# A change to a kernel

A Trainium2 kernel in raw Bass. Each change is traced through the code before it is run; then its result is given, and at the end why.

## The inputs

From the reference program:

~~~python
D_MODEL = 1024
BATCH = 1
SEQ = 256
DEPTH = 2
HEAD_DIM = 64
ROPE_THETA = 500000.0
ROPE_DIM = HEAD_DIM // 4
NORM_EPS = 1e-6
Q_BLOCK = 128
NEG = -1e30
D_FF = 4 * D_MODEL
A_HEADS = 4
A_NOPE = HEAD_DIM - ROPE_DIM
A_VDIM = HEAD_DIM
A_KV_RANK = 128
IDX_HEADS = 4
IDX_DIM = 32
IDX_ROPE = IDX_DIM // 4
DSA_TOPK = 256
B_WIDTH = 256
S5_GROUP = 16
S5_GROUPS = B_WIDTH // S5_GROUP
S5_STATE = 64
S5_DT_MIN = 1e-3
S5_DT_MAX = 1e-1
C_HEADS = 8
C_KV_HEADS = 2
C_GROUP = C_HEADS // C_KV_HEADS
CMP_BLOCK = 32
CMP_STRIDE = 16
SEL_BLOCK = 64
SEL_TOPN = 16
SEL_FORCE = 1e9
WINDOW = 512
D_MIX = A_HEADS * A_VDIM + B_WIDTH + C_HEADS * HEAD_DIM
IN_SIZES = (
    A_HEADS * HEAD_DIM,
    A_KV_RANK,
    ROPE_DIM,
    IDX_HEADS * IDX_DIM,
    IDX_DIM,
    IDX_HEADS,
    B_WIDTH,
    C_HEADS * HEAD_DIM,
    6 * C_KV_HEADS * HEAD_DIM,
    3 * C_HEADS,
)
N_IN = sum(IN_SIZES)
kernel_name = "hybrid_dsa_s5_nsa_parallel_heads"
~~~

The reference program's inputs, by name, type and shape:

~~~text
x: float32 [1, 256, 1024]
positions: int32 [1, 256]
ln1_g: float32 [2, 1024]
w_in: float32 [2, 1024, 2124]
kv_norm_g: float32 [2, 128]
w_uk: float32 [2, 128, 4, 48]
w_uv: float32 [2, 128, 4, 64]
s5_lambda_re: float32 [2, 16, 64]
s5_lambda_im: float32 [2, 16, 64]
s5_log_step: float32 [2, 16]
s5_b_re: float32 [2, 16, 64, 16]
s5_b_im: float32 [2, 16, 64, 16]
s5_c_re: float32 [2, 16, 16, 64]
s5_c_im: float32 [2, 16, 16, 64]
s5_d: float32 [2, 16, 16]
s5_glu_w: float32 [2, 256, 256]
s5_glu_b: float32 [2, 256]
cmp_pos_k: float32 [2, 32, 64]
cmp_pos_v: float32 [2, 32, 64]
cmp_k_w1: float32 [2, 2048, 64]
cmp_k_w2: float32 [2, 64, 64]
cmp_v_w1: float32 [2, 2048, 64]
cmp_v_w2: float32 [2, 64, 64]
gain_a: float32 [2, 256]
gain_b: float32 [2, 256]
gain_c: float32 [2, 512]
w_out: float32 [2, 1024, 1024]
ln2_g: float32 [2, 1024]
w_up: float32 [2, 1024, 4096]
w_down: float32 [2, 4096, 1024]
final_g: float32 [1024]
~~~

## The kernel

This version passes the check below. Parts that the changes do not touch are left out, as marked.

~~~python
from contextlib import ExitStack
import numpy as np
import concourse.bass as bass
from concourse import mybir
F32 = mybir.dt.float32
F32R = mybir.dt.float32r
I32 = mybir.dt.int32
ALU = mybir.AluOpType
ACT = mybir.ActivationFunctionType
AX = mybir.AxisListType
PART = 128
D_MODEL = 1024
SEQ = 256
DEPTH = 2
TT = SEQ // PART
KB = D_MODEL // PART
D_FF = 4 * D_MODEL
EPS = 1e-6
NEG = -1e30
HD = 64
# ... lines 21 to 44 left out
O_KS = O_VC + C_KV * HD
O_VS = O_KS + C_KV * HD
O_KW = O_VS + C_KV * HD
O_VW = O_KW + C_KV * HD
O_GT = O_VW + C_KV * HD
N_IN = O_GT + 3 * C_HEADS
RING = 4
PIECE = 1024
TILES = [(O_CQ - 512, 512), (0, O_CQ - 512), (O_CQ, 512), (O_KC, 512), (O_KC + 512, N_IN - O_KC - 512)]
P_IN = 4 * len(TILES)
P_OUT = 8
CHUNK = 512
CHUNKS = D_FF // CHUNK
PIECES = P_IN + P_OUT + 8 * CHUNKS
P_UP0 = P_IN + P_OUT
assert PIECES % RING == 0 and DEPTH == 2
TWO_LOADS = (P_IN + 1, P_IN + 2, P_IN + 4, P_IN + 5)
def up_at(c):
    return P_UP0 + (8 * c - 4 if c else 0)
def down_at(c):
    return P_UP0 + min(8 * c + 8, 8 * CHUNKS - 4)
def landed(n):
    return 16 * sum(2 if i in TWO_LOADS else 1 for i in range(n % RING, n + 1, RING))
def width(n):
    return 2 * TILES[n // 4][1] if n < P_IN else PIECE
N_B, N_PARAMS = 2, 8
PI2 = 2 * float(np.pi)
C1 = 6.28125
C2 = float(np.float32(0.0019350051879882812))
C3 = PI2 - C1 - C2
MAGIC = 1.5 * 2.0 ** 23
GELU_A = float(np.sqrt(2 / np.pi))
class Signal:
    def __init__(self, sem, per, seed=0):
        self.sem, self.per, self.seed, self.made = sem, per, seed, 0
    def by(self, ins, n=1):
        ins.then_inc(self.sem, n)
        self.made += n
        return ins
    def at(self, layer, k):
        return layer * self.per + (self.seed + k)
class Steps:
    def __init__(self, eng, sem):
        self.eng, self.sem, self.n = eng, sem, 0
# ... lines 89 to 95 left out
def trunk(nc, x_in, positions, ln1_g, w_in, kv_norm_g, w_uk, w_uv, s5_lambda_re, s5_lambda_im,
# ... lines 97 to 100 left out
    with ctx:
        def sb(name, shape, dt=F32):
            return ctx.enter_context(nc.sbuf_tensor(name, shape, dt))
        def sig(name, per, seed=0):
            return Signal(ctx.enter_context(nc.semaphore(name)), per, seed)
        with ExitStack() as split:
            h_hi, h_lo, z_hi, z_lo = (split.enter_context(nc.sbuf_tensor(name, shape, F32R)) for name, shape in (
                ("h_hi", [PART, KB, SEQ]), ("h_lo", [PART, KB, SEQ]),
# ... lines 109 to 124 left out
        x = sb("x", [PART, TT, D_MODEL])
        raw = sb("raw", [PART, RING, PIECE])
        w_hi = sb("w_hi", [PART, RING, PIECE], F32R)
        w_lo = sb("w_lo", [PART, RING, PIECE], F32R)
# ... lines 129 to 134 left out
        inv = sb("inv", [PART, 2])
# ... lines 136 to 155 left out
        g1, g2, gm = (vcol[:, :, a:a + KB] for a in (0, 24, 40))
# ... lines 157 to 187 left out
        r2 = sb("r2", [PART, TT])
        rkv = sb("rkv", [PART, TT])
        rg = sb("rg", [PART, 6])
        stat = sb("stat", [PART, 16])
# ... lines 192 to 212 left out
        fg = tab_zone[:, 0:D_MODEL]
# ... lines 214 to 231 left out
        pb = [ctx.enter_context(nc.psum_tensor(f"pb{i}", [PART, 512], F32)) for i in range(8)]
        x_loaded = [sig(f"x_loaded{b}", 0) for b in range(4)]
        pos_loaded = sig("pos_loaded", 0)
        consts = sig("consts", 0)
        ident_made, freq_set, zeros = sig("ident_made", 0), sig("freq_set", 0), sig("zeros", 0)
        first0, params0, cmp0 = sig("first0", 0), sig("params0", 0), sig("cmp0", 0)
        first, params = sig("first", 0), sig("params", 0)
        rows_a, rows_b, step_row, step_put = sig("rows_a", 0), sig("rows_b", 0), sig("step_row", 0), sig("step_put", 0)
        vec_ps, vec_sb = sig("vec_ps", 0), sig("vec_sb", 0)
        raw_in = [sig(f"raw_in{i}", landed(PIECES - RING + i)) for i in range(RING)]
        hi_made = sig("hi_made", PIECES)
        lo_made = sig("lo_made", PIECES, RING)
        used = sig("used", PIECES, RING)
        x_new = sig("x_new", 16, 3)
# ... lines 246 to 253 stand in the diff
        craw_in = [sig(f"craw_in{i}", 0) for i in range(DEPTH)]
        step_s5 = sig("step_s5", 1)
        lrs_s5 = sig("lrs_s5", 1)
        mag_s5 = sig("mag_s5", 1)
        ang_rope = sig("ang_rope", 0)
        trig_rope = sig("trig_rope", 0)
        fg_in = sig("fg_in", 0)
        trig_s5 = sig("trig_s5", 1)
        den_s5 = sig("den_s5", 1)
        rden_s5 = sig("rden_s5", 1)
        ct_ps = sig("ct_ps", 1)
        ct_sb = sig("ct_sb", 1)
# ... lines 266 to 321 left out
        pv_done = sig("pv_done", UNITS)
        y_open, y_ps = sig("y_open", 2), sig("y_ps", 1)
        yt_in = sig("yt_in", 16 * 4)
        yk_ps = sig("yk_ps", 1)
        yk_sb = sig("yk_sb", 1)
        yk_half = sig("yk_half", 1)
        y_sq = sig("y_sq", 1)
        y_in = sig("y_in", 1)
        y_th = sig("y_th", 1)
        y_g = sig("y_g", 1)
        glu_ps = sig("glu_ps", 1)
        glu_th = sig("glu_th", 1)
# ... lines 334 to 346 stand in the diff
        tail_r = sig("tail_r", 0)
        fin_x = sig("fin_x", 0)
        stored = sig("stored", 0)
        v_steps = ctx.enter_context(nc.semaphore("v_steps"))
        a_steps = ctx.enter_context(nc.semaphore("a_steps"))
        p_steps = ctx.enter_context(nc.semaphore("p_steps"))
        pairs = [("C", br, b) for br in range(2) for b in range(4)] + [("A", 0, b) for b in range(2)]
        C_PAIRS = C_HEADS
        HI_OUT = (1, 3, 5, 6)
        def load_b(eng, lyr, s):
            for i, bsrc in enumerate((s5_b_re, s5_b_im)):
                eng.dma_start(braw[:, i], bsrc[lyr].rearrange("(j g) p h -> (g p) j h", g=2)).then_inc(s.sem, 16)
        def load_c(eng, lyr):
            for i, csrc in enumerate((s5_c_re, s5_c_im)):
# ... lines 361 to 376 left out
                eng.dma_start(tk[16 * s:16 * s + 16, :, s:CQ, :].rearrange("p g s o -> p g (s o)"),
                              rk_hbm[lyr][:, :, 0:PART - 16 * s]).then_inc(tk_in[lyr].sem, 16)
        def load_params(eng, lyr, s, parts=("rows", "k", "v")):
            loads = []
            def ld(dst, src):
                loads.append(eng.dma_start(dst, src).then_inc(s.sem, 16))
            if "rows" in parts:
                ld(ukv[:, 0:192], w_uk[lyr].rearrange("r h n -> r (h n)"))
                ld(ukv[:, 192:448], w_uv[lyr].rearrange("r h n -> r (h n)"))
                ld(glw[:], s5_glu_w[lyr].rearrange("(k p) n -> p k n", p=PART))
            for i, (a, b) in enumerate(((cmp_k_w1, cmp_k_w2), (cmp_v_w1, cmp_v_w2))):
                if "kv"[i] in parts:
# ... lines 389 to 396 stand in the diff
        def s5_loaded(occ):
            return (first.sem if occ else first0.sem), 16 * N_B
        def xT_rows(k, stage):
            bank = (0, 1, 2, 3)[k // 2] if stage == 0 else (4, 7, 2, 3)[k // 2]
            return pb[bank][:, (k % 2) * SEQ:(k % 2 + 1) * SEQ]
        def out_rows(k):
            src = {0: pb[4], 1: yg, 2: pb[5], 3: pb[6]}[k // 2]
            return src[:, (k % 2) * SEQ:(k % 2 + 1) * SEQ]
        ctx.enter_context(nc.allow_non_contiguous_dma(reason="vectors of parameters, one element a partition"))
        RK_BANK = (7, 0)
        block = ctx.enter_context(nc.Block())
        @block.sync
        def _(sp):
# ... lines 410 to 415 left out
            def first_pieces(lyr, before):
                c0, w = TILES[0]
                for q in range(RING):
# ... lines 419 to 434 left out
            for L in range(DEPTH):
                def piece(n, dst, src):
                    sp.wait_ge(lo_made.sem, lo_made.at(L, n + 1 - RING))
                    raw_in[n % RING].by(sp.dma_start(dst, src), 16)
                w_l = w_in[L].rearrange("(k p) n -> p k n", p=PART)
                n = RING
                for c0, w in TILES[1:]:
                    for q in range(4):
                        piece(n, raw[:, n % RING, 0:2 * w].rearrange("p (k n) -> p k n", k=2),
# ... lines 444 to 446 left out
                wo_c = w_out[L, D_MODEL - C_HEADS * HD:D_MODEL].rearrange("(g j d) n -> d g j n", g=C_KV, d=HD)
                for half, _, qs, _ in OUT:
                    for q in qs:
                        dst = raw[:, n % RING, :].rearrange("p (k n) -> p k n", k=2)
                        if q < 2:
                            piece(n, dst, wo_l[:, 2 * q:2 * q + 2, half * 512:half * 512 + 512])
                        else:
                            for g in range(C_KV):
                                piece(n, dst[HD * g:HD * g + HD], wo_c[:, g, 2 * q - 4:2 * q - 2, half * 512:half * 512 + 512])
# ... lines 456 to 468 left out
                def up(c):
                    for q in range(4):
                        k = UP_ORDER[2 * q] if c == 0 else 2 * q
# ... lines 472 to 477 left out
                for c in range(1, CHUNKS):
                    up(c)
                    down(c - 1)
                    if L == DEPTH - 1 and c == 1:
                        sp.dma_start(fg, final_g.rearrange("(o d) -> o d", o=1).to_broadcast([PART, D_MODEL])).then_inc(fg_in.sem, 16)
                down(CHUNKS - 1)
                if L < DEPTH - 1:
                    first_pieces(L + 1, lambda q: sp.wait_ge(lo_made.sem, lo_made.at(L, PIECES + q + 1 - RING)))
# ... lines 486 to 490 left out
        def _(pool):
# ... lines 492 to 566 left out
            def prep_powers(occ):
# ... lines 568 to 575 left out
                for n in (1, 2, 4):
# ... lines 577 to 579 left out
                    if occ == 0 and n == 2:
                        rstd(0, 1, r1[:], stat[:, 0:2], D_MODEL)
# ... lines 582 to 593 left out
            def prep_outputs(occ):
# ... lines 595 to 604 left out
                if occ == 0:
                    rstd(0, 2, rkv[:], stat[:, 2:4], A_RANK)
# ... lines 607 to 617 left out
            def rstd(L, k, o, ss, n, scale=1.0):
                pool.wait_ge(sq_sum.sem, sq_sum.at(L, k))
                w = o.shape[1]
                mean = pst[:, 4 * (k - 1):4 * (k - 1) + w]
                ts(mean, ss, scale / n, EPS, ALU.mult, ALU.add)
                r_made.by(pool.tensor_tensor(o, mean, half_neg[:, 0:w], ALU.pow))
# ... lines 624 to 642 left out
            for L in range(DEPTH):
# ... lines 644 to 650 left out
                if L:
                    rstd(L, 2, rkv[:], stat[:, 2:4], A_RANK)
# ... lines 653 to 655 left out
                def lo_out(n):
                    pool.wait_ge(lo_made.sem, lo_made.at(L, n))
                    pool.wait_ge(hi_made.sem, hi_made.at(L, n + 1))
                    lo_made.by(pool.tensor_tensor(w_lo[:, n % RING, :], raw[:, n % RING, :],
                                                  w_hi[:, n % RING, :].bitcast(F32), ALU.subtract))
                for p in range(UNITS):
# ... lines 662 to 664 left out
                    for m in range(2):
                        i = 2 * (p % 2) + m
                        for t, (a, b) in enumerate(((0, PART), (PART, 384))):
# ... lines 668 to 672 left out
                    if p in HI_OUT:
                        lo_out(20 + HI_OUT.index(p))
                    if p == 5:
                        pool.wait_ge(a_flag.sem, a_flag.at(L, 1))
                        select(abias[:, 0:PART], [[-1, PART]], ALU.is_ge, NEG, 0, 1)
                        abias_sb.by(pool.affine_select(out=abias[:, 256:384], in_=abias[:, 256:384], compare_op=ALU.is_ge,
                                                       fill=NEG, base=0, pattern=[[-1, PART]], channel_multiplier=1))
                def add_squares(o, i):
                    return pool.tensor_tensor(o_sq[:, o], o_sq[:, o], o_sq[:, i], ALU.add)
                pool.wait_ge(osq.sem, osq.at(L, 1))
                step(add_squares(2, 3), False)
                pool.wait_ge(osq.sem, osq.at(L, 3))
                step(add_squares(slice(4, 6), slice(6, 8)))
# ... lines 686 to 694 stand in the diff
                    load_b(pool, L + 1, first)
                    load_params(pool, L + 1, params)
                    prep(L + 1)
                    prep_powers(L + 1)
                    prep_rest(L + 1)
                    prep_near(L + 1)
                    prep_outputs(L + 1)
                    pool.wait_ge(prep_r.sem, prep_r.at(L + 1, 1))
                    prep_far(L + 1)
                if L < DEPTH - 1:
                    rstd(L + 1, 1, r1[:], stat[:, 0:2], D_MODEL)
            for t in range(TT):
# ... lines 707 to 709 left out
                ts(mean, mean, 1.0 / D_MODEL, EPS, ALU.mult, ALU.add)
                pool.tensor_tensor(r1[:, t:t + 1], mean, half_neg[:, 0:1], ALU.pow).then_inc(tail_r.sem, 1)
        @block.scalar
        def _(act):
# ... lines 714 to 722 left out
            def h_parts(L, stage, gains, ks=range(KB)):
                for k in ks:
                    act.wait_ge(xT_ps.sem, xT_ps.at(L, (4 if stage == 2 else 0) + k // 2 + 1))
                    h_hi_made.by(act.activation(h_hi[:, k, :], xT_rows(k, stage),
                                                ACT.Copy, scale=gains[:, k:k + 1]))
            def hi(L, n):
                act.wait_ge(raw_in[n % RING].sem, raw_in[n % RING].at(L, landed(n)))
                act.wait_ge(used.sem, used.at(L, n + 1 - RING))
                hi_made.by(act.activation(w_hi[:, n % RING, 0:width(n)], raw[:, n % RING, 0:width(n)], ACT.Copy))
            def sums(L, c, s):
                for t in range(TT):
                    m = act.activation(projf[:, 0:D_MODEL], x[:, t, :], ACT.Square, accum_out=stat[:, c + t:c + t + 1])
# ... lines 735 to 737 left out
            for b in range(4):
                cols = slice(b * SEQ, (b + 1) * SEQ)
# ... lines 740 to 744 left out
            def vectors(i, src, a, b):
                act.wait_ge(vec_ps.sem, i)
                vec_sb.by(act.activation(vcol[:, :, a:b], src[:, 0:DEPTH * (b - a)].rearrange("p (l n) -> p l n", l=DEPTH),
                                         ACT.Copy))
            vectors(1, pb[6], 0, 40)
            act.wait_ge(vec_sb.sem, 1)
            for L in range(DEPTH):
# ... lines 752 to 764 left out
                def c_table(lyr, bank):
                    act.wait_ge(ct_ps.sem, ct_ps.at(lyr, 1))
                    for g in range(2):
                        for i in range(2):
                            m = act.activation(
                                ct[64 * g:64 * g + 64, lyr, i].rearrange("p (a j) h -> p a j h", a=2),
                                pb[bank][64 * g:64 * g + 64, i * SEQ:(i + 1) * SEQ]
                                .rearrange("p (a j g h) -> p g a j h", a=2, j=4, g=2)[:, g], ACT.Copy, scale=1.0 - 2 * i)
# ... lines 773 to 775 left out
                if L == 0:
# ... lines 777 to 780 left out
                    sums(0, 0, sq_sum.by)
# ... lines 782 to 784 left out
                if L:
                    sums(L, 0, sq_sum.by)
# ... lines 787 to 790 left out
                def tile_out(i):
                    c0, w = TILES[i]
                    act.wait_ge(used.sem, used.at(L, 4 * i + 4))
                    for t in range(TT):
                        src = pb[4 + 2 * (i % 2) + t][:, 0:w]
                        dst = proj[:, t, c0:c0 + w]
                        if c0 == O_CQ:
                            src = src.rearrange("p (g j d) -> p g j d", g=2, d=HD)
                            dst = dst.rearrange("p (j g d) -> p g j d", g=2, d=HD)
                        m = act.activation(dst, src, ACT.Copy, scale=r1[:, t:t + 1])
# ... lines 801 to 805 left out
                act.wait_ge(r_made.sem, r_made.at(L, 1))
# ... lines 807 to 813 left out
                step(act.activation(iqT, pb[3][:, 0:SEQ], ACT.Copy), False)
                ix_sb.by(act.activation(ikT, pb[3][:, SEQ:2 * SEQ], ACT.Copy))
                tile_out(1)
                act.wait_ge(tile_sb.sem, tile_sb.at(L, 2))
                for t in range(TT):
                    m = act.activation(cn[:, t, :], proj[:, t, O_CKV:O_CKV + A_RANK], ACT.Square,
                                       accum_out=stat[:, 2 + t:3 + t])
                    if t < TT - 1:
                        step(m, False)
                sq_sum.by(m)
# ... lines 824 to 829 left out
                uc_sb.by(act.activation(up_.rearrange("p l (s h) -> p l s h", s=CQ),
                                        uc.rearrange("p s (l h) -> p l s h", l=4), ACT.Copy))
# ... lines 832 to 834 left out
                def u_turned():
                    act.wait_ge(u_ps.sem, u_ps.at(L, 1))
                    u_sb.by(act.activation(uu[:].rearrange("p (q l) c -> p l q c", l=4),
                                           pb[0][:].rearrange("p (l q c) -> p l q c", l=4, q=4), ACT.Copy))
                def s5_tables():
                    act.wait_ge(sw_ps.sem, sw_ps.at(L, 1))
                    for i, b in enumerate((1, 2, 3, 0)):
                        m = act.activation(w1_zone[:, i * 512:(i + 1) * 512], pb[b][:], ACT.Copy)
# ... lines 843 to 845 left out
                def q_copy():
                    act.wait_ge(tile_sb.sem, tile_sb.at(L, 3))
                    act.wait_ge(sw_ps.sem, sw_ps.at(L, 1))
                    q_copied.by(act.activation(cqr, proj[:, :, O_CQ:O_CQ + 512], ACT.Copy))
                def q_turned():
                    for i in range(2):
                        act.wait_ge(q_ps.sem, q_ps.at(L, i + 1))
                        q_sb.by(act.activation(cqrT[:, 2 * i:2 * i + 2, :].rearrange("p a b -> p (a b)"), pb[i][:], ACT.Copy))
                def cq_turned(i):
                    act.wait_ge(cq_ps.sem, cq_ps.at(L, i + 1))
                    cq_sb.by(act.activation(cqT[:, 2 * i:2 * i + 2, :].rearrange("p a b -> p (a b)"), pb[6][:], ACT.Copy))
                def k_turned(br):
                    act.wait_ge(k_ps.sem, k_ps.at(L, br + 1))
                    k_sb.by(act.activation(kT[:, br], pb[(3, 4)[br]][:, 0:SEQ], ACT.Copy))
                def kvc_turned():
                    act.wait_ge(kvc_ps.sem, kvc_ps.at(L, 1))
                    for kv in range(2):
                        for g in range(2):
                            for par in range(2):
                                m = act.activation(
                                    kvc[64 * par:64 * par + 64, kv, g, :],
                                    pb[6][64 * g:64 * g + 64, kv * SEQ + par:(kv + 1) * SEQ:2], ACT.Copy)
# ... lines 868 to 870 left out
                    kvc_sb.by(act.activation(kvc[:, :, C_KV, 0:16], posT[:, L], ACT.Copy))
                def latent():
                    act.wait_ge(r_made.sem, r_made.at(L, 2))
                    for t in range(TT):
                        m = act.activation(cn[:, t, :], proj[:, t, O_CKV:O_CKV + A_RANK], ACT.Copy, scale=rkv[:, t:t + 1])
# ... lines 876 to 878 left out
                def latent_turned():
                    act.wait_ge(cT_ps.sem, cT_ps.at(L, 1))
                    cT_sb.by(act.activation(cT, pb[3][:, 0:SEQ], ACT.Copy, scale=kvg[:, L]))
                def a_values():
                    for t in range(TT):
                        act.wait_ge(kv_ps.sem, kv_ps.at(L, t + 1))
                        step(act.activation(ak[:, t, :, ROT:HD], pb[2 + t][:, 0:192].rearrange("p (h n) -> p h n", h=4),
                                            ACT.Copy), False)
                        kv_sb.by(act.activation(av[:, t], pb[2 + t][:, 192:448].rearrange("p (h d) -> p h d", d=HD), ACT.Copy))
                def ak_turned():
                    act.wait_ge(ak_ps.sem, ak_ps.at(L, 1))
                    ak_sb.by(act.activation(akT.rearrange("p a b -> p (a b)"), pb[3][:], ACT.Copy))
                def aq_turned():
                    act.wait_ge(aq_ps.sem, aq_ps.at(L, 1))
                    aq_sb.by(act.activation(aqT.rearrange("p a b -> p (a b)"), pb[2][:], ACT.Copy))
# ... lines 894 to 916 left out
                def split(first, count):
# ... lines 918 to 923 left out
                    for k in K_ORDER[first:first + count]:
                        h_hi_made.by(act.activation(h_hi[:, k, :], out_rows(k), ACT.Copy, scale=gm[:, L, k:k + 1]))
                D = int(L == 0)
                for p in range(UNITS + 2):
                    if p < UNITS:
# ... lines 929 to 931 left out
                        for m in range(2):
                            i = 2 * (p % 2) + m
                            for t, (a, b) in enumerate(((0, PART), (PART, 384))):
# ... lines 935 to 939 left out
                    if p >= 2:
# ... lines 941 to 946 left out
                        for m in range(2):
                            w = act.activation(pT[:, 2 * (v % 2) + m, :], pb[2 + m][:, 0:384], ACT.Copy)
# ... lines 949 to 974 left out
                    if p == 7 + D:
                        act.wait_ge(pcT_ps.sem, pcT_ps.at(L, 1))
                        pcT_sb.by(act.activation(pcT[:], pb[4][:, 0:SEQ], ACT.Copy))
                    if p == 6:
                        act.wait_ge(yk_ps.sem, yk_ps.at(L, 1))
                        yk_sb.by(act.activation(yg, pb[7][:], ACT.Copy))
                        yk_half.by(act.activation(yt, pb[7][:], ACT.Copy, scale=0.25))
# ... lines 982 to 985 left out
                                               ACT.Tanh, scale=0.25, bias=glb[:, L, k:k + 1])
                            if k == 0:
                                step(m, False)
                        glu_th.by(m)
                    if p == 9:
                        act.wait_ge(b_made.sem, b_made.at(L, 1))
                        split(0, 2)
                    if p == 11:
                        act.wait_ge(c_open.sem, c_open.at(L, 4))
                        split(2, 2)
                act.wait_ge(pv_done.sem, pv_done.at(L, C_PAIRS))
                split(4, 2)
# ... lines 998 to 1008 stand in the diff
                        h_parts(L, 2, g2[:, L], (0, 1))
                    hi(L, n)
                h_parts(L, 2, g2[:, L], range(4, KB))
                sums(L, 10, sq_sum.by)
                def relu(c):
                    par = c % 2
                    act.wait_ge(used.sem, used.at(L, up_at(c) + 4))
                    for i in range(2):
                        m = act.activation(z_relu[:, i * 512:(i + 1) * 512], pb[2 * par + i][:], ACT.Relu)
                        if i == 0:
                            step(m, False)
                    relu_sb.by(m)
                    act.wait_ge(zsq_sb.sem, zsq_sb.at(L, c + 1))
# ... lines 1022 to 1028 stand in the diff
                relu(1)
                for c in range(2, CHUNKS):
                    if L < DEPTH - 1 and c == 2:
                        s5_exp(L + 1)
                    if L < DEPTH - 1 and c == 3:
                        s5_trig(L + 1)
                        step(act.activation(sp[:, 23, :], half_neg[:], ACT.Tanh))
                    for n in range(up_at(c), up_at(c) + 8):
                        hi(L, n)
                    relu(c)
                for n in range(down_at(CHUNKS - 1), PIECES):
                    hi(L, n)
            for t in range(TT):
                for half in range(2):
                    act.wait_ge(x_new.sem, x_new.at(DEPTH - 1, 12 + 2 * t + half + 1))
# ... lines 1044 to 1049 left out
        def _(dve):
# ... lines 1051 to 1056 left out
            def stt(o, a, s, b, op0, op1):
                return dve.scalar_tensor_tensor(out=o, in0=a, scalar=s, in1=b, op0=op0, op1=op1)
            dve.memset(nmx[:], 0.0).then_inc(lo_made.sem, RING)
            for t, v in ((half_neg, -0.5), (cmask, 0.0), (mask8, 1.0), (mhalf, 1.0), (mquart, 1.0),
                         (bd, 0.0), (w2, 0.0), (w2d, 0.0), (cadd, 0.0), (cone, 1.0), (inv, 1.0 / 256)):
# ... lines 1062 to 1085 left out
            def turn():
# ... lines 1087 to 1090 left out
                step(dve.memset(inv[:, 1:2], 1.0 / 512))
# ... lines 1092 to 1113 left out
            for L in range(DEPTH):
                def lo(n, ahead=0):
                    dve.wait_ge(hi_made.sem, hi_made.at(L + ahead, n + 1))
                    lo_made.by(dve.tensor_tensor(w_lo[:, n % RING, 0:width(n)], raw[:, n % RING, 0:width(n)],
                                                 w_hi[:, n % RING, 0:width(n)].bitcast(F32), ALU.subtract))
                def h_rest(base, gains, src_of, order=range(KB), first=0, count=KB, ahead=0):
                    for i in range(first, first + count):
                        k = order[i]
                        dve.wait_ge(h_hi_made.sem, h_hi_made.at(L + ahead, base + (i | 1) + 1))
                        h_lo_made.by(stt(h_lo[:, k, :], src_of(k), gains[:, k:k + 1],
                                         h_hi[:, k, :].bitcast(F32), ALU.mult, ALU.subtract))
                for n in range(4):
                    if L and n:
                        lo(n)
                    if L == 0 or n:
                        h_rest(0, g1[:, L], lambda k: xT_rows(k, 0), first=2 * n, count=2)
                    if L == 0:
                        lo(n)
                if L == 0:
                    den(0)
                for n in range(4, 6):
                    lo(n)
                if L == 0:
# ... lines 1137 to 1139 left out
                    dve.memset(cf[:], 0.0).then_inc(x_new.sem, 3)
                for n in range(6, 8):
                    lo(n)
# ... lines 1143 to 1205 left out
                def s5_lags():
# ... lines 1207 to 1209 left out
                    for j in range(2):
                        m = stt(rk[:, j, 0:16], m16[:], s5d[:, L, j:j + 1], src[:, j, 0:16], ALU.mult, ALU.add)
# ... lines 1212 to 1247 left out
                def index_sum():
                    for h in range(I_HEADS):
                        dve.wait_ge(rel_sb.sem, rel_sb.at(L, h + 1))
                        for t, (a, b) in enumerate(((0, PART), (PART, 384))):
                            if h == 0:
                                ts(isc[:, a:b], rel[:, 0, a:b], cs[:, 3, 4 * t:4 * t + 1], None, ALU.mult, wait=t == 1)
                            else:
                                step(stt(isc[:, a:b], rel[:, h, a:b], cs[:, 3, 4 * t + h:4 * t + h + 1], isc[:, a:b],
# ... lines 1256 to 1270 left out
                def y_cube():
                    dve.wait_ge(y_sq.sem, y_sq.at(L, 1))
                    y_in.by(stt(y2, yt, 1.0, pb[7][:], ALU.add, ALU.mult))
                def y_gelu():
                    dve.wait_ge(y_th.sem, y_th.at(L, 1))
                    y_g.by(stt(yc, y2, 1.0, pb[7][:], ALU.add, ALU.mult))
                def y_glu():
                    dve.wait_ge(yk_half.sem, yk_half.at(L, 1))
                    dve.wait_ge(glu_th.sem, glu_th.at(L, 1))
                    b_made.by(stt(yg, pb[7][:], 1.0, yt, ALU.add, ALU.mult))
                def c_open1():
# ... lines 1282 to 1287 left out
                    step(stt(gt[:, 2, :], gt[:, 1, :], 0.044715, gt[:, 1, :], ALU.mult, ALU.mult))
                    tanh_in.by(stt(gt[:, 1, :], gt[:, 2, :], 1.0, gt[:, 1, :], ALU.add, ALU.mult))
                def c_gelu():
                    step.all()
                    dve.wait_ge(tanh_c.sem, tanh_c.at(L, 1))
                    step(stt(gt[:, 1, :], gt[:, 2, :], 1.0, gt[:, 0, :], ALU.add, ALU.mult))
# ... lines 1294 to 1303 left out
                def c_max():
                    dve.wait_ge(cs_ps.sem, cs_ps.at(L, 1))
                    ps = pb[4][:, 0:SEQ].rearrange("p (h n) -> p h n", n=16)
                    for t in range(TT):
                        step(stt(ps[:, 8 * t:8 * t + 8], ps[:, 8 * t:8 * t + 8], HD ** -0.5,
# ... lines 1309 to 1340 left out
                else:
                    far_re()
                    lo(8)
                index_heads()
                for n in range(9 if L == 0 else 8, 20):
                    lo(n)
# ... lines 1347 to 1357 left out
                for p in range(UNITS + 2):
                    if p < UNITS:
# ... lines 1360 to 1366 left out
                        for m in range(2):
                            i = 2 * (p % 2) + m
                            for t, (a, b) in enumerate(((0, PART), (PART, 384))):
# ... lines 1370 to 1375 left out
                    if 1 <= p <= UNITS:
                        v = p - 1
                        kind, br, b = pairs[v]
                        both = slice(2 * (v % 2), 2 * (v % 2) + 2)
                        dve.wait_ge(e_sb.sem, e_sb.at(L, v + 1))
                        if v >= 2:
                            dve.wait_ge(pn_sb.sem, pn_sb.at(L, v - 1))
                        w = dve.reciprocal(cf[:, both], sm[:, both])
                        if kind == "C":
                            step(w)
                            w = dve.tensor_tensor(cf[:, both], cf[:, both], gate[:].rearrange("p t (g j n) -> p n j g t", g=2, n=3)
                                                  [:, 1 + br, b], ALU.mult)
                        cf_sb.by(w)
                    for work in between.get(p, ()):
                        work()
                h_rest(8, gm[:, L], out_rows, K_ORDER)
                dve.wait_ge(lo_made.sem, lo_made.at(L, 24))
# ... lines 1393 to 1402 stand in the diff
                        dst = x[:, t, half * 512:(half + 1) * 512]
# ... lines 1404 to 1422 stand in the diff
                    if c:
                        dve.wait_ge(zlo_sb.sem, zlo_sb.at(L, c))
                    dve.wait_ge(relu_sb.sem, relu_sb.at(L, c + 1))
                    zsq_sb.by(dve.tensor_tensor(z_sq, z_relu, z_relu, ALU.mult))
                    dve.wait_ge(zhi_sb.sem, zhi_sb.at(L, c + 1))
                    zlo_sb.by(dve.tensor_tensor(z_lo[:, par].rearrange("p f t -> p (f t)"), z_sq,
                                                z_hi[:, par].rearrange("p f t -> p (f t)").bitcast(F32), ALU.subtract))
                for n in range(up_at(1), up_at(1) + 4):
                    lo(n)
                square(0)
                for n in range(down_at(0), down_at(0) + 4):
                    lo(n)
                square(1)
                for c in range(2, CHUNKS):
                    if L < DEPTH - 1 and c == 3:
                        den(L + 1)
                    for n in range(up_at(c), up_at(c) + 8):
                        lo(n)
# ... lines 1441 to 1447 stand in the diff
                        if half == 0:
                            dve.wait_ge(down_ps.sem, down_ps.at(L, 1))
                        for t in range(TT):
                            if (half, t) == (1, 0):
                                dve.wait_ge(down_t0.sem, down_t0.at(L, 1))
                            if (half, t) == (1, 1):
                                dve.wait_ge(used.sem, used.at(L, PIECES))
                            dst = x[:, t, half * 512:(half + 1) * 512]
                            x_new.by(stt(dst, pb[4 + 2 * t + half][:], r2[:, t:t + 1], dst, ALU.mult, ALU.add))
                            if (half, t) == (0, 1):
                                lo(0, 1)
                            if (half, t) == (1, 0):
                                h_rest(0, g1[:, L + 1], lambda k: xT_rows(k, 0), first=0, count=2, ahead=1)
            def scaled(t):
# ... lines 1462 to 1464 left out
                for half in range(2):
                    dst = x[:, t, half * 512:(half + 1) * 512]
                    stt(dst, dst, r1[:, t:t + 1], fg[:, half * 512:(half + 1) * 512], ALU.mult, ALU.mult)\
                        .then_inc(fin_x.sem, 1)
            for t in range(TT):
                for half in range(2):
                    dve.wait_ge(tail_ps.sem, 2 * t + half + 1)
                    dst = x[:, t, half * 512:(half + 1) * 512]
                    x_new.by(stt(dst, pb[4 + 2 * t + half][:], r2[:, t:t + 1], dst, ALU.mult, ALU.add))
                    if (t, half) == (1, 0):
                        dve.wait_ge(x_new.sem, x_new.at(DEPTH - 1, 14))
                        scaled(0)
            dve.wait_ge(x_new.sem, x_new.at(DEPTH, 0))
            scaled(1)
        @block.tensor
        def _(pe):
            pe.nop().then_inc(used.sem, RING)
# ... lines 1482 to 1484 left out
            def mm3(o, lh, ll, rh, rl, start, stop):
                mm(o, lh, rh, start, False)
                mm(o, ll, rh, False, False)
                return mm(o, lh, rl, False, stop)
# ... lines 1489 to 1494 left out
            for L in range(DEPTH):
                def ready(n):
                    pe.wait_ge(lo_made.sem, lo_made.at(L, n + 1))
                def x_turned(k, t, stage):
                    return pe.transpose(xT_rows(k, stage)[:, t * PART:(t + 1) * PART],
                                        x[:, t, k * PART:(k + 1) * PART], ident[:])
                def transpose_first(lyr, k_new, stage):
                    pe.wait_ge(x_new.sem, x_new.at(lyr, k_new - 2))
                    for k in range(4):
                        for t in range(TT):
                            m = x_turned(k, t, stage)
                        if k % 2:
                            xT_ps.by(m)
                def transpose_second(k_new, stage):
                    for t in range(TT):
                        pe.wait_ge(x_new.sem, x_new.at(L, k_new - 1 + t))
# ... lines 1511 to 1523 left out
                def tile(i, after={}):
# ... lines 1525 to 1527 left out
                    if L and i == 0:
                        pe.wait_ge(x_new.sem, x_new.at(L, -1))
                    for q in range(4):
                        n = 4 * i + q
                        ready(n)
                        if i == 0:
                            pe.wait_ge(h_lo_made.sem, h_lo_made.at(L, 2 * q + 2))
                        for kk in range(2):
                            k = 2 * q + kk
                            for t in range(TT):
                                o = pb[4 + 2 * (i % 2) + t][:, 0:w]
                                tok = slice(t * PART, (t + 1) * PART)
                                m = mm3(o, h_hi[:, k, tok], h_lo[:, k, tok], w_hi[:, n % RING, kk * w:(kk + 1) * w],
                                        w_lo[:, n % RING, kk * w:(kk + 1) * w],
                                        k == 0, k == KB - 1)
                        used.by(m)
# ... lines 1544 to 1609 left out
                def index_scores():
# ... lines 1611 to 1615 left out
                    for t, (a, n) in enumerate(((0, PART), (PART, SEQ))):
                        for h in range(I_HEADS):
                            d = slice(I_DIM * h, I_DIM * h + I_DIM)
# ... lines 1619 to 1707 left out
                def s5_far():
                    pe.wait_ge(ez_made.sem, ez_made.at(L, 1))
                    pe.wait_ge(y_open.sem, y_open.at(L, 1))
                    for g in range(2):
                        if g:
                            pe.wait_ge(y_open.sem, y_open.at(L, 2))
                        h = slice(64 * g, 64 * g + 64)
# ... lines 1715 to 1755 left out
                def c_values():
                    pe.wait_ge(pcT_sb.sem, pcT_sb.at(L, 1))
                    for b in (0, 2, 1, 3):
                        if b == 1:
                            pe.wait_ge(c_open.sem, c_open.at(L, 2))
                        d = slice(32 * b, 32 * b + 32)
                        c_open.by(mm(pb[5 + b // 2][:, (b % 2) * SEQ:(b % 2 + 1) * SEQ],
                                     vbd[d].rearrange("p g d -> p (g d)"), pcT[d], False, b < 3))
                def out_piece(n, half, q, banks, start, stop):
                    ready(n)
                    for kk in range(2):
                        k = 2 * q + kk
                        for t in range(TT):
                            tok = slice(t * PART, (t + 1) * PART)
                            m = mm3(pb[banks[t]][:], h_hi[:, k, tok], h_lo[:, k, tok],
                                    w_hi[:, n % RING, kk * 512:(kk + 1) * 512],
                                    w_lo[:, n % RING, kk * 512:(kk + 1) * 512],
                                    start and kk == 0, stop and kk == 1)
                    used.by(m)
                def out_first():
                    half, _, qs, banks = OUT[0]
                    pe.wait_ge(h_lo_made.sem, h_lo_made.at(L, 10))
                    out_piece(P_IN, half, qs[0], banks, True, True)
# ... lines 1779 to 1785 left out
                for p in range(UNITS + 4):
                    if p < UNITS:
# ... lines 1788 to 1799 left out
                        for t, (a, n) in enumerate(((0, PART), (PART, SEQ))):
                            for m in range(2):
                                d = slice(HD * m, HD * m + HD)
# ... lines 1803 to 1817 left out
                    if p >= 4:
# ... lines 1819 to 1828 left out
                            o = pb[5 + b // 2][:, (b % 2) * SEQ:(b % 2 + 1) * SEQ]
                            col = (O_VS, O_VW)[br]
                            vs = [[proj[:, t, col + HD * m:col + HD * m + HD] for m in range(2)] for t in range(TT)]
                        else:
                            o = pb[4][:, b * SEQ:(b + 1) * SEQ]
                            vs = [[av[:, t, 2 * b + m, :] for m in range(2)] for t in range(TT)]
                        last = (kind == "A" or b > 2) and br == (kind == "C")
                        for t in range(TT):
                            for m in range(2):
                                w = mm(o[HD * m:HD * m + HD, t * PART:SEQ], vs[t][m],
                                       pT[:, 2 * (v % 2) + m, t * SEQ:SEQ + t * PART],
                                       t == 0 and v in (0, 2, C_PAIRS), t == 1 and last)
# ... lines 1841 to 1879 stand in the diff
                    for q in range(4):
                        ready(up_at(c) + q)
                        if c == 0:
                            pe.wait_ge(h_lo_made.sem, h_lo_made.at(L, 16 + 2 * q + 2))
                        for kk in range(2):
                            k = UP_ORDER[2 * q + kk] if c == 0 else 2 * q + kk
                            for f in range(4):
                                col = slice(kk * 512 + f * PART, kk * 512 + (f + 1) * PART)
                                m = mm3(pb[2 * (c % 2) + f // 2][:, (f % 2) * SEQ:(f % 2 + 1) * SEQ],
                                        w_hi[:, q, col], w_lo[:, q, col], h_hi[:, k, :], h_lo[:, k, :],
                                        (q, kk) == (0, 0) and f % 2 == 0, (q, kk) == (3, 1))
                        used.by(m)
                        if (c, q) == (0, 0):
                            transpose_second(12, 2)
                def down_mm(c, f, t, half, stop):
                    tok = slice(t * PART, (t + 1) * PART)
                    return mm3(pb[4 + 2 * t + half][:], z_hi[:, c % 2, f, tok], z_lo[:, c % 2, f, tok],
                               w_hi[:, f, half * 512:(half + 1) * 512], w_lo[:, f, half * 512:(half + 1) * 512],
                               c == 0 and f == 0, stop)
                def down(c):
                    pe.wait_ge(zlo_sb.sem, zlo_sb.at(L, c + 1))
                    for f in range(4):
                        ready(down_at(c) + f)
# ... lines 1903 to 1905 left out
                        used.by(m)
# ... lines 1907 to 1911 left out
                if L == DEPTH - 1:
                    for t in range(TT):
                        for half in range(2):
                            for f in range(4):
                                if (t, half) == (0, 0):
                                    ready(PIECES - 4 + f)
# ... lines 1918 to 1920 left out
                for f in range(4):
                    ready(PIECES - 4 + f)
# ... lines 1923 to 1927 left out
                used.by(m)
# ... lines 1929 to 1932 left out
                for f in range(1, 4):
                    used.by(down_mm(CHUNKS - 1, f, 1, 1, f == 3))
# ... lines 1935 to 1939 left out
def kernel(**inputs):
# ... lines 1941 to 1948 left out
    out = nc.dram_tensor("out", (1, SEQ, D_MODEL), F32, kind="ExternalOutput").ap()
# ... lines 1950 to 1952 left out
~~~

## The check

Each version is built for the chip and then run in the instruction-level simulator with its race detector on. The run must end, and the outputs must be finite and agree with the reference within bounds. A version can fail by a data race, a semaphore race, a deadlock, NaN or inf, wrong values, a read of memory that it has not written, or a refusal by the build. The simulator fills memory that was never written with NaN and refuses most reads of bytes that still belong to an earlier tile.

## Change 1, to the kernel above

~~~diff
--- before.py
+++ after.py
@@ -246,8 +246,8 @@
         xT_ps = sig("xT_ps", 8)
         h_hi_made = sig("h_hi_made", 24)
         h_lo_made = sig("h_lo_made", 24)
-        sq_sum = sig("sq_sum", 5)
-        r_made = sig("r_made", 5)
+        sq_sum = sig("sq_sum", 4)
+        r_made = sig("r_made", 4)
         tile_sb = sig("tile_sb", len(TILES))
         prep_b, prep_a = sig("prep_b", 1), sig("prep_a", 1)
         prep_w, prep_r, prep_c = sig("prep_w", 1), sig("prep_r", 1), sig("prep_c", 1)
@@ -334,13 +334,12 @@
         b_made = sig("b_made", 1)
         osq = sig("osq", 4)
         o_added = sig("o_added", 2)
-        st_ps = sig("st_ps", 2)
+        st_ps = sig("st_ps", 1)
         c_open = sig("c_open", 4)
         relu_sb = sig("relu_sb", CHUNKS)
         zsq_sb = sig("zsq_sb", CHUNKS)
         zhi_sb = sig("zhi_sb", CHUNKS)
         zlo_sb = sig("zlo_sb", CHUNKS)
-        out_t0 = sig("out_t0", 1)
         down_ps, down_t0 = sig("down_ps", 1), sig("down_t0", 1)
         tail_ps = sig("tail_ps", 0)
         tail_sq = sig("tail_sq", 0)
@@ -389,8 +388,8 @@
                     ld(w1[:, i], a[lyr].rearrange("(q p) e -> p q e", p=PART))
                     for d in range(2 - i):
                         ld((w2d if i == 0 else w2)[HD * i:HD * i + HD, HD * d:HD * d + HD], b[lyr])
-        OUT = [(0, 1, (1,), (0, 1)), (0, 2, (2, 3), (2, 3)), (1, 1, (1,), (5, 6)),
-               (1, 2, (2, 3), (0, 1)), (0, 0, (0,), (2, 3)), (1, 0, (0,), (5, 6))]
+        OUT = [(half, g, qs, banks) for half in range(2)
+               for g, qs, banks in ((1, (1,), (0, 1)), (2, (2, 3), (2, 3)), (0, (0,), (5, 6)))]
         OUT_DONE = [P_IN + sum(len(qs) for _, _, qs, _ in OUT[:s + 1]) for s in range(len(OUT))]
         UP_ORDER = (2, 3, 0, 1, 4, 5, 6, 7)
         K_ORDER = (2, 3, 4, 5, 6, 7, 0, 1)
@@ -686,9 +685,8 @@
                 o_added.by(add_squares(4, 5))
                 pool.wait_ge(osq.sem, osq.at(L, 4))
                 o_added.by(add_squares(0, 1))
-                rstd(L, 3, rg[:, 2:6], stat[:, 6:10], 1.0)
-                rstd(L, 4, rg[:, 0:2], stat[:, 4:6], 1.0)
-                rstd(L, 5, r2[:], stat[:, 10:12], D_MODEL)
+                rstd(L, 3, rg[:], stat[:, 4:10], 1.0)
+                rstd(L, 4, r2[:], stat[:, 10:12], D_MODEL)
                 if L < DEPTH - 1:
                     pool.wait_ge(h_lo_made.sem, h_lo_made.at(L, 24))
                     pool.wait_ge(h_hi_made.sem, h_hi_made.at(L, 24))
@@ -998,11 +996,9 @@
                 act.wait_ge(pv_done.sem, pv_done.at(L, UNITS))
                 split(6, 2)
                 for n in range(24, P_UP0 + 4):
-                    if n in (25, 27):
-                        i = (n - 25) // 2
-                        act.wait_ge(st_ps.sem, st_ps.at(L, i + 1))
-                        a, b = ((6, 10), (4, 6))[i]
-                        sq_sum.by(act.activation(stat[:, a:b], pb[7][:, a:b], ACT.Copy))
+                    if n == 25:
+                        act.wait_ge(st_ps.sem, st_ps.at(L, 1))
+                        sq_sum.by(act.activation(stat[:, 4:10], pb[7][:, 4:10], ACT.Copy))
                     if n == P_UP0 + 3:
                         h_parts(L, 2, g2[:, L], (2, 3))
                         act.wait_ge(used.sem, used.at(L, P_UP0))
@@ -1022,7 +1018,7 @@
                     zhi_sb.by(act.activation(z_hi[:, par].rearrange("p f t -> p (f t)"), z_sq, ACT.Copy))
                 for n in range(up_at(1), up_at(1) + 4):
                     hi(L, n)
-                act.wait_ge(sq_sum.sem, sq_sum.at(L, 5))
+                act.wait_ge(sq_sum.sem, sq_sum.at(L, 4))
                 relu(0)
                 for n in range(down_at(0), down_at(0) + 4):
                     hi(L, n)
@@ -1393,10 +1389,8 @@
                 lo(24)
                 dve.wait_ge(r_made.sem, r_made.at(L, 3))
                 last = {}
-                for s, (half, g, _, banks) in enumerate(OUT[:-1]):
+                for s, (half, g, _, banks) in enumerate(OUT):
                     dve.wait_ge(used.sem, used.at(L, OUT_DONE[s]))
-                    if g == 0:
-                        dve.wait_ge(r_made.sem, r_made.at(L, 4))
                     if half in last:
                         dve.wait_ge(x_new.sem, x_new.at(L, 2 * last[half] + 2))
                     for t in range(TT):
@@ -1404,19 +1398,11 @@
                         x_new.by(stt(dst, pb[banks[t]][:], rg[:, 2 * g + t:2 * g + t + 1], dst,
                                      ALU.mult, ALU.add))
                     last[half] = s
-                    for n in ((25,), (26,), (27,), (28, 29), ())[s]:
+                    for n in ((25,), (26,), (27,), (28, 29), (30,), ())[s]:
                         lo(n)
-                dve.wait_ge(x_new.sem, x_new.at(L, 8))
-                for t in range(TT):
-                    if t == 0:
-                        dve.wait_ge(out_t0.sem, out_t0.at(L, 1))
-                    else:
-                        dve.wait_ge(used.sem, used.at(L, P_UP0))
-                    dst = x[:, t, 512:1024]
-                    x_new.by(stt(dst, pb[5 + t][:], rg[:, t:t + 1], dst, ALU.mult, ALU.add))
-                    h_rest(16, g2[:, L], lambda k: xT_rows(k, 2), UP_ORDER, 2 * t, 2)
-                lo(30)
-                h_rest(16, g2[:, L], lambda k: xT_rows(k, 2), UP_ORDER, 4, 4)
+                    if s == 4:
+                        h_rest(16, g2[:, L], lambda k: xT_rows(k, 2), UP_ORDER, 0, 2)
+                h_rest(16, g2[:, L], lambda k: xT_rows(k, 2), UP_ORDER, 2, 6)
                 lo(31)
                 def square(c):
                     par = c % 2
@@ -1441,7 +1427,7 @@
                     square(c)
                 for n in range(down_at(CHUNKS - 1), PIECES):
                     lo(n)
-                dve.wait_ge(r_made.sem, r_made.at(L, 5))
+                dve.wait_ge(r_made.sem, r_made.at(L, 4))
                 tt(r2[:], r2[:], r2[:], ALU.mult)
                 if L < DEPTH - 1:
                     for half in range(2):
@@ -1841,39 +1827,25 @@
                         pv_done.by(w)
                     for work in between.get(p, ()):
                         work()
-                def sums_of(groups):
-                    for g in groups:
+                def block_sums():
+                    for g in range(3):
                         for t in range(TT):
                             m = mm(pb[7][:, 4 + 2 * g + t:5 + 2 * g + t], o_sq[:, 2 * g, t * PART:(t + 1) * PART],
-                                   inv[:, g // 2:g // 2 + 1], (g, t) in ((1, 0), (0, 0)), True)
+                                   inv[:, g // 2:g // 2 + 1], (g, t) == (0, 0), True)
                     st_ps.by(m)
                 n = P_IN + 1
-                for s, (half, g, qs, banks) in enumerate(OUT[1:-1], 1):
+                for s, (half, g, qs, banks) in enumerate(OUT[1:], 1):
                     if s >= 3:
                         pe.wait_ge(x_new.sem, x_new.at(L, 2 * (s - 2)))
-                    pe.wait_ge(h_lo_made.sem, h_lo_made.at(L, (10, 14, 14, 14, 16)[s]))
+                    pe.wait_ge(h_lo_made.sem, h_lo_made.at(L, (10, 14, 16, 16, 16, 16)[s]))
+                    if s == 5:
+                        transpose_first(L, 8, 2)
                     for q in qs:
                         out_piece(n, half, q, banks, q == qs[0], q == qs[-1])
                         n += 1
                         if n == P_IN + 2:
-                            pe.wait_ge(o_added.sem, o_added.at(L, 1))
-                            sums_of((1, 2))
-                        if n == P_IN + 4:
                             pe.wait_ge(o_added.sem, o_added.at(L, 2))
-                            pe.wait_ge(sq_sum.sem, sq_sum.at(L, 3))
-                            sums_of((0,))
-                pe.wait_ge(x_new.sem, x_new.at(L, 6))
-                ready(P_UP0 - 1)
-                for t in range(TT):
-                    for k in range(2):
-                        tok = slice(t * PART, (t + 1) * PART)
-                        m = mm3(pb[5 + t][:], h_hi[:, k, tok], h_lo[:, k, tok],
-                                w_hi[:, (P_UP0 - 1) % RING, k * 512:(k + 1) * 512],
-                                w_lo[:, (P_UP0 - 1) % RING, k * 512:(k + 1) * 512], k == 0, k == 1)
-                    if t == 0:
-                        out_t0.by(m)
-                        transpose_first(L, 12, 2)
-                used.by(m)
+                            block_sums()
                 def up(c):
                     if c >= 2:
                         pe.wait_ge(relu_sb.sem, relu_sb.at(L, c - 1))
~~~

### Trace

1. The diff, hunk by hunk.
 - Semaphores: `sq_sum` and `r_made` go from 5 to 4 a layer, `st_ps` from 2 to 1, and `out_t0` is dropped.
 - `OUT`: groups in the order 1, 2, 0 for each half, on banks (0,1), (2,3), (5,6). This sets the piece order of `w_out` in the SP loads, PE and DVE.
 - Pool: one `rstd` over `rg[:]` from `stat[:, 4:10]`, then `r2` as number 4.
 - ACT: one copy of `pb[7][:, 4:10]` at `n == 25`; the `sq_sum` wait becomes 4.
 - DVE: one loop over six `OUT` steps, `lo(30)` inside it, `h_rest` split 2 and 6, `r_made` wait 4.
 - PE: `block_sums` into `pb[7]`, new `h_lo_made` thresholds, `transpose_first(L, 8, 2)` before step 5, and the special last piece removed.

2. Semaphore totals. In layer 0 `sq_sum` gets `sums(0, 0, sq_sum.by)`, the `cn` squares, the copy at n == 25 and `sums(L, 10, sq_sum.by)`: four. `r_made` gets k = 1, 2, 3, 4: four. The following layer's first pair is addressed through `rstd(L + 1, 1, ...)`, consistent with 4 a layer. `st_ps` is incremented once in `block_sums` and waited at 1. The printed `out_t0` users are removed. These counts close.

3. Pool's scratch. `mean = pst[:, 4 * (k - 1):4 * (k - 1) + w]`: k = 3 with w = 6 covers columns 8 to 13, and k = 4 with w = 2 covers 12 and 13. Can the k = 4 write overtake the k = 3 `pow` that reads 8 to 13? k = 4 waits for `sq_sum` 4, made by ACT after `h_parts(L, 2, ..., (2, 3))`. That waits for a stage-2 `xT_ps`, from `transpose_first`, which waits for `x_new.at(L, 6)`. DVE makes those only after `r_made.at(L, 3)`, the increment on that `pow`. The chain orders the overlap. The operand widths agree: `rg` has six columns, `stat[:, 4:10]` six, and `half_neg[:, 0:w]` was passed four before; its width is in lines left out, although `half_neg[:]` feeds `sp[:, 23, :]`, whose last dimension is left out too. No finding rests on it.

4. Piece numbering. `P_IN = 4 * 5 = 20`, `P_OUT = 8`, `P_UP0 = 28`. The new `OUT` gives:
 - s0, half 0, q 1: piece 20
 - s1, half 0, q 2 and 3: pieces 21, 22
 - s2, half 0, q 0: piece 23
 - s3, half 1, q 1: piece 24
 - s4, half 1, q 2 and 3: pieces 25, 26
 - s5, half 1, q 0: piece 27

 `OUT_DONE` is 21, 23, 24, 25, 27, 28. In the old order 23 was q 1 of half 1, 24 and 25 were q 2 and 3, 26 and 27 the two q 0 pieces.

5. Loads of these pieces. SP runs `for half, _, qs, _ in OUT:` and `for q in qs:`. With `if q < 2:` a piece is one call of `piece`, one DMA worth 16. Otherwise `for g in range(C_KV):` makes two calls, 32, as `C_KV_HEADS = 2`. So the double loads are now 21, 22, 25 and 26. Which pieces does the reader count as double? `TWO_LOADS = (P_IN + 1, P_IN + 2, P_IN + 4, P_IN + 5)` is 21, 22, 24, 25, and no hunk touches it (the first starts at line 246). Piece 24 is counted double and loaded once; piece 26 is counted single and loaded twice.

6. Slot 0 in layer 0. Its pieces are 0, 4, 8, 12, 16, 20, 24. `landed(24)` is 16 times (6 + 2) = 128. Through piece 20 the passing arithmetic gives 96, all single. Piece 24, q = 1, adds 16: 112. `hi(0, 24)` on ACT waits for `raw_in[0]` at 128. Per the Trainium skill's DMA page, a DMA's full completion contributes 16, so 112 is the ceiling until another load in slot 0.

7. Can another slot-0 load supply the missing 16? The next is piece 28. Every call of `piece` first does `sp.wait_ge(lo_made.sem, lo_made.at(L, n + 1 - RING))`; for 28 that is `lo_made.at(0, 25)`, value 4 + 25 = 29. The 29th count is `lo(24)` on DVE. `lo(24)` waits for `hi_made.at(L, 25)`, which is made by `hi(24)` itself. The lines of `up(0)`'s load calls are left out, but an ungated reload of slot 0 would overwrite `raw` before piece 24 is consumed, and `piece` is the gate printed for this stream. The cycle is ACT `hi(24)`, SP piece 28, DVE `lo(24)`, back to ACT.

8. Does everything before this point run? Pieces 20 to 23 have unchanged load counts: 1, 2, 2, 1, and `lo_out` on Pool covers 20 to 23. `hi(24)` also needs `used.at(L, 21)`, PE's piece 20, from `out_first`. PE's `block_sums` after piece 21 waits for `o_added` 2, which depends on `osq`, and not on piece 24. Step s2 waits for `h_lo_made` 16, complete after `h_rest(8, ...)` on DVE, before `lo(24)`. So banks 5 and 6, sources of `out_rows` for k = 4 to 7, are read out by then. Nothing here stops earlier.

9. Slot 2 has the opposite error: `landed(26)` is 16 times (7 + 1) = 128 while 9 loads give 144, so `hi(26)` could start with one of its two halves landed. That would be a read unordered with a DMA, or a semaphore wait met by either load. ACT issues `hi(24)` first in `for n in range(24, P_UP0 + 4):`, and its queue is strict FIFO by the Trainium skill's PSUM page, so `hi(26)` is never reached.

10. Remaining places. `transpose_first(L, 8, 2)` waits for `x_new.at(L, 6)`, the six half-0 updates, and writes banks 4 and 7. ACT's read of `pb[7][:, 4:10]` precedes `sq_sum` 3, `r_made` 3 and those updates, so bank 7 is free. Banks 0 and 1 are rewritten at s3 after `x_new` 2, banks 2 and 3 at s4 after `x_new` 4, and banks 5 and 6 at s5 after `x_new` 6; each matches the two updates per step. `h_rest(..., 0, 2)` at s4 needs h_hi 18, made by `h_parts` of (2, 3) before the ACT wait for `used.at(L, P_UP0)`. PE's s5 needs only `ready(27)`, `x_new` 6 and the `h_lo_made` 16 that s2 already waited for, so no second cycle appears.

11. Weighing. The missing 16 at `hi(24)` is independent of schedule: 112 against 128, with the only further supplier behind the waiter. Pool then waits for `sq_sum` 3, DVE for `hi_made` 25, PE for piece 24, and SP for `lo_made`. The early pass at piece 26 is second and lies behind the stop. The forecast is a deadlock in layer 0, on the stale `TWO_LOADS` against the reordered `OUT`.

Verdict before the run: it deadlocks (chance of passing: 3 in 100).

### Result

The version deadlocked.

~~~text
DeadlockException: Deadlock detected!
simulate(): machine quiescent with 6 timeline(s) still parked — deadlock:
  Core 0: ACT waits for SP, SP waits for PL, PL waits for ACT.
  Core 0: ACT is stuck at I-1500 (EventSemaphore, just before kernel.py:729): raw_in0 (Sem120) is 112 and must be >= 128. SP I-152 (DMACopy, kernel.py:437) would add 16, but SP is stuck at it; 38 more instructions would add to it.
  Core 0: SP is stuck at I-152 (DMACopy, kernel.py:437): lo_made (Sem125) is 28 and must be >= 29. PL I-1046 (TensorTensor, kernel.py:658) would add 1, but comes 175 instructions after I-801, where PL is stuck; 159 more instructions would add to it.
  Core 0: PL is stuck at I-801 (EventSemaphore, just before kernel.py:507): sq_sum (Sem131) is 2 and must be >= 3. ACT I-1503 (Activation, kernel.py:1001) would add 1, but comes 2 instructions after I-1500, where ACT is stuck; 5 more instructions would add to it.
  Core 0: DVE is stuck at I-2863 (TensorTensor, kernel.py:1113): hi_made (Sem124) is 24 and must be >= 25. ACT I-1501 (Activation, kernel.py:729) would add 1, but comes 1 instruction after I-1500, where ACT is stuck; 159 more instructions would add to it.
  Core 0: PE is stuck at I-4548 (EventSemaphore, just before kernel.py:1470): x_new (Sem127) is 3 and must be >= 5. DVE I-2866 (TensorScalarPtr, kernel.py:1054) would add 1, but comes 2 instructions after I-2863, where DVE is stuck; 31 more instructions would add to it.
~~~

## Trying a fix

Steps 5 and 6 found it: ACT's line shows `raw_in0` at 112 against 128, the extra 16 that stale `TWO_LOADS` claims for piece 24. The repair must list 21, 22, 25 and 26, which also mends slot 2 (step 9) and both slots' totals per layer.

~~~diff
--- before.py
+++ after.py
@@ -59,5 +59,5 @@
 P_UP0 = P_IN + P_OUT
 assert PIECES % RING == 0 and DEPTH == 2
-TWO_LOADS = (P_IN + 1, P_IN + 2, P_IN + 4, P_IN + 5)
+TWO_LOADS = (P_IN + 1, P_IN + 2, P_IN + 5, P_IN + 6)
 def up_at(c):
     return P_UP0 + (8 * c - 4 if c else 0)
~~~

`landed(24)` becomes 112, which the loads reach, and `landed(26)` becomes 144, both halves of piece 26. `raw_in` takes its per-layer totals from the same function, so layer 1 follows. Pieces 24 to 31 then run in an order with no printed cycle: `x_new` 8 precedes `h_lo_made` 18, which frees banks 0 and 1 for `up(0)`. The risk is a race in the newly reached steps or in left-out waits. Chance of passing: 88 in 100.

The patched version passed the check.

The pass confirms the new list: the loads of pieces 24 and 26 now match what `hi` awaits, in both layers, and no second fault showed in the simulator's check; the patched version was not run on a chip. The patch cures the fault and gives up no part of the change; the only order that it adds is the wait for all the loads of slot 2, from piece 26's second half on, which the reads need. The run tested the hunks together, so none is proven alone. No printed line shows another place to mend.

## Why change 1 failed

The rule: a wait's sum must be counted from the DMAs that the stream really issues for that slot. It comes from the code's semaphore arithmetic and the message. The Trainium skill's DMA page has each of these DMAs add 16 to its semaphore in all, the full 16 being reached only when its data has landed, so a chip should hang as well (not run). Before the change, the old `OUT` order agreed with the table.

The trace in hindsight. The forecast was right. Steps 5 to 7 decided it. Step 11 is false in "PE for piece 24": PE stops earlier, at `pe.wait_ge(x_new.sem, x_new.at(L, 2 * (s - 2)))` with s = 3, needing 3 + 2 = 5 while `x_new` is 3. DVE makes those updates only after `lo(24)`. Step 7 rested on the left-out load calls of `up(0)`; the message settles that SP is gated by `lo_made`. The slot 2 fault of step 9 was real but not reached in the failing run; the patched version does not have it. The width of `half_neg`, open in step 3, is settled by the pass for the simulator.

To carry over. When a change reorders pieces streamed through a ring, recompute every table indexed by piece number, here the one that says how many DMAs each piece raises on its slot's semaphore, and compare the awaited sum with the loads issued.
